# Value matmuls of the two 64-wide heads that share an output block, issued as one interleaved group

A Trainium2 kernel in raw Bass, reviewed for correctness before it was run.

## The reference

~~~python
import math
import jax, jax.numpy as jnp
from jax import lax
import numpy as np
D_MODEL = 1024
BATCH = 1
SEQ = 256
DEPTH = 2
HEAD_DIM = 64
BRANCH_WIDTH = D_MODEL // 2
MIX_WIDTH = 2 * BRANCH_WIDTH
IN_WIDTH = 4 * MIX_WIDTH
N_HEADS_A = BRANCH_WIDTH // (2 * HEAD_DIM)
N_HEADS_B = BRANCH_WIDTH // HEAD_DIM
N_HEADS_C = BRANCH_WIDTH // HEAD_DIM
N_HEADS_D = BRANCH_WIDTH // HEAD_DIM
DIL_PAIRS = ((128, 1), (512, 4), (2048, 16))
MOBA_BLOCK = 256
MOBA_TOPK = 3
MOBA_CHUNK = 32
Q_BLOCK = 128
N_EVEN = (DEPTH + 1) // 2
N_ODD = DEPTH // 2
EPS = 1e-6
NEG_INF = -1e30
kernel_name = 'hybrid_diff_dilated_moba_stickbreak'
def rms_norm(x, w):
    xf = x.astype(jnp.float32)
    y = xf * lax.rsqrt(jnp.mean(xf * xf, axis=-1, keepdims=True) + EPS)
    return (y * w.astype(jnp.float32)).astype(x.dtype)
def alibi_slopes(n):
    return jnp.asarray(np.array([2.0 ** (-8.0 * (h + 1) / n) for h in range(n)], np.float32))
def split_heads(t, n):
    b, s, _ = t.shape
    return t.reshape(b, s, n, -1).transpose(0, 2, 1, 3)
def merge_heads(t):
    b, h, s, d = t.shape
    return t.transpose(0, 2, 1, 3).reshape(b, s, h * d)
def unblock(o):
    nb, b, h, blk, d = o.shape
    return o.transpose(1, 2, 0, 3, 4).reshape(b, h, nb * blk, d)
def diff_attention(q, k, v, q_norm, k_norm, lam, subln, lambda_init):
    b, s, _ = q.shape
    h = N_HEADS_A
    q = rms_norm(q.reshape(b, s, h, 2, HEAD_DIM), q_norm).transpose(0, 2, 3, 1, 4)
    k = rms_norm(k.reshape(b, s, h, 2, HEAD_DIM), k_norm).transpose(0, 2, 3, 1, 4)
    v = split_heads(v, h)
    lam = lam.astype(jnp.float32)
    lam_full = jnp.exp(jnp.sum(lam[0] * lam[1])) - jnp.exp(jnp.sum(lam[2] * lam[3])) + lambda_init
    slopes = alibi_slopes(h)
    scale = HEAD_DIM ** -0.5
    nb = s // Q_BLOCK
    kpos = jnp.arange(s)
    qb = q.reshape(b, h, 2, nb, Q_BLOCK, HEAD_DIM).transpose(3, 0, 1, 2, 4, 5)
    def block(args):
        qblk, i = args
        qpos = i * Q_BLOCK + jnp.arange(Q_BLOCK)
        dist = (qpos[:, None] - kpos[None, :]).astype(jnp.float32)
        bias = jnp.where(dist >= 0, -slopes[:, None, None] * dist, NEG_INF)
        sc = jnp.einsum('bhmqd,bhmkd->bhmqk', qblk, k).astype(jnp.float32) * scale + bias[None, :, None]
        p = jax.nn.softmax(sc, axis=-1)
        attn = p[:, :, 0] - lam_full * p[:, :, 1]
        return jnp.einsum('bhqk,bhkd->bhqd', attn.astype(v.dtype), v)
    o = unblock(lax.map(block, (qb, jnp.arange(nb))))
    o = rms_norm(o, subln) * (1.0 - lambda_init)
    return merge_heads(o)
def dilated_attention(q, k, v, q_norm, k_norm):
    b, s, _ = q.shape
    h = N_HEADS_B
    q = rms_norm(split_heads(q, h), q_norm)
    k = rms_norm(split_heads(k, h), k_norm)
    v = split_heads(v, h)
    slopes = alibi_slopes(h)
    scale = HEAD_DIM ** -0.5
    nb = s // Q_BLOCK
    qb = q.reshape(b, h, nb, Q_BLOCK, HEAD_DIM).transpose(2, 0, 1, 3, 4)
    def block(args):
        qblk, i = args
        qpos = i * Q_BLOCK + jnp.arange(Q_BLOCK)
        maxes, denoms, outs = [], [], []
        for window, dilation in DIL_PAIRS:
            offs = jnp.arange(window // dilation + 1) * dilation
            kidx = qpos[:, None] - offs[None, :]
            valid = kidx >= 0
            kidx = jnp.maximum(kidx, 0)
            kg = jnp.take(k, kidx, axis=2)
            vg = jnp.take(v, kidx, axis=2)
            sc = jnp.einsum('bhqd,bhqwd->bhqw', qblk, kg).astype(jnp.float32) * scale
            sc = sc - slopes[:, None, None] * offs.astype(jnp.float32)
            sc = jnp.where(valid, sc, NEG_INF)
            m = jnp.max(sc, axis=-1, keepdims=True)
            e = jnp.exp(sc - m)
            l = jnp.sum(e, axis=-1, keepdims=True)
            outs.append(jnp.einsum('bhqw,bhqwd->bhqd', (e / l).astype(v.dtype), vg).astype(jnp.float32))
            maxes.append(m)
            denoms.append(l)
        m_all = jnp.stack(maxes)
        wts = jnp.stack(denoms) * jnp.exp(m_all - jnp.max(m_all, axis=0))
        o = jnp.sum(wts * jnp.stack(outs), axis=0) / jnp.sum(wts, axis=0)
        return o.astype(v.dtype)
    return merge_heads(unblock(lax.map(block, (qb, jnp.arange(nb)))))
def moba_attention(q, k, v, q_norm, k_norm):
    b, s, _ = q.shape
    h = N_HEADS_C
    q = rms_norm(split_heads(q, h), q_norm)
    k = rms_norm(split_heads(k, h), k_norm)
    v = split_heads(v, h)
    nkb = -(-s // MOBA_BLOCK)
    pad = nkb * MOBA_BLOCK - s
    k_blk = jnp.pad(k, ((0, 0), (0, 0), (0, pad), (0, 0))).reshape(b, h, nkb, MOBA_BLOCK, HEAD_DIM)
    v_blk = jnp.pad(v, ((0, 0), (0, 0), (0, pad), (0, 0))).reshape(b, h, nkb, MOBA_BLOCK, HEAD_DIM)
    k_mean = jnp.mean(k_blk.astype(jnp.float32), axis=3)
    n_sel = min(MOBA_TOPK, nkb)
    n_keys = n_sel * MOBA_BLOCK
    slopes = alibi_slopes(h)
    scale = HEAD_DIM ** -0.5
    nc = s // MOBA_CHUNK
    qc = q.reshape(b, h, nc, MOBA_CHUNK, HEAD_DIM).transpose(2, 0, 1, 3, 4)
    offs = jnp.arange(MOBA_BLOCK)
    blk_ids = jnp.arange(nkb)
    bi = jnp.arange(b)[:, None, None, None]
    hi = jnp.arange(h)[None, :, None, None]
    def chunk(args):
        qblk, i = args
        qpos = i * MOBA_CHUNK + jnp.arange(MOBA_CHUNK)
        own = (i * MOBA_CHUNK) // MOBA_BLOCK
        gate = jnp.einsum('bhqd,bhnd->bhqn', qblk.astype(jnp.float32), k_mean)
        gate = jnp.where(blk_ids < own, gate, NEG_INF)
        _, sel = lax.top_k(gate, n_sel)
        sel_valid = jnp.repeat(jnp.arange(n_sel) < own, MOBA_BLOCK)
        kg = k_blk[bi, hi, sel].reshape(b, h, MOBA_CHUNK, n_keys, HEAD_DIM)
        vg = v_blk[bi, hi, sel].reshape(b, h, MOBA_CHUNK, n_keys, HEAD_DIM)
        kpos_sel = (sel[..., None] * MOBA_BLOCK + offs).reshape(b, h, MOBA_CHUNK, n_keys)
        dist_sel = (qpos[:, None] - kpos_sel).astype(jnp.float32)
        sc_sel = jnp.einsum('bhqd,bhqnd->bhqn', qblk, kg).astype(jnp.float32) * scale - slopes[:, None, None] * dist_sel
        sc_sel = jnp.where(sel_valid, sc_sel, NEG_INF)
        k_own = lax.dynamic_index_in_dim(k_blk, own, axis=2, keepdims=False)
        v_own = lax.dynamic_index_in_dim(v_blk, own, axis=2, keepdims=False)
        dist_own = (qpos[:, None] - (own * MOBA_BLOCK + offs)[None, :]).astype(jnp.float32)
        sc_own = jnp.einsum('bhqd,bhkd->bhqk', qblk, k_own).astype(jnp.float32) * scale - slopes[:, None, None] * dist_own
        sc_own = jnp.where(dist_own >= 0, sc_own, NEG_INF)
        p = jax.nn.softmax(jnp.concatenate([sc_sel, sc_own], axis=-1), axis=-1).astype(v.dtype)
        return (jnp.einsum('bhqn,bhqnd->bhqd', p[..., :n_keys], vg)
                + jnp.einsum('bhqk,bhkd->bhqd', p[..., n_keys:], v_own))
    return merge_heads(unblock(lax.map(chunk, (qc, jnp.arange(nc)))))
def stick_breaking_attention(q, k, v):
    b, s, _ = q.shape
    h = N_HEADS_D
    q = split_heads(q, h)
    k = split_heads(k, h)
    v = split_heads(v, h)
    scale = HEAD_DIM ** -0.5
    nb = s // Q_BLOCK
    kpos = jnp.arange(s)
    qb = q.reshape(b, h, nb, Q_BLOCK, HEAD_DIM).transpose(2, 0, 1, 3, 4)
    def block(args):
        qblk, i = args
        qpos = i * Q_BLOCK + jnp.arange(Q_BLOCK)
        strict = kpos[None, :] < qpos[:, None]
        z = jnp.einsum('bhqd,bhkd->bhqk', qblk, k).astype(jnp.float32) * scale
        log_keep = jnp.where(strict, jax.nn.log_sigmoid(-z), 0.0)
        log_a = jax.nn.log_sigmoid(z) + lax.cumsum(log_keep, axis=3, reverse=True) - log_keep
        a = jnp.where(strict, jnp.exp(log_a), 0.0)
        return jnp.einsum('bhqk,bhkd->bhqd', a.astype(v.dtype), v)
    return merge_heads(unblock(lax.map(block, (qb, jnp.arange(nb)))))
def setup_inputs(seed: int = 0) -> dict:
    key = jax.random.key(seed)
    ks = jax.random.split(key, 15)
    f32 = jnp.float32
    def nrm(k, shape, sd):
        return jax.random.normal(k, shape, f32) * sd
    return {
        'x': nrm(ks[0], (BATCH, SEQ, D_MODEL), 1.0),
        'c': nrm(ks[1], (BATCH, D_MODEL), 1.0),
        'norm_w': 1.0 + nrm(ks[2], (DEPTH, D_MODEL), 0.02),
        'w_mod': nrm(ks[3], (DEPTH, D_MODEL, 3 * D_MODEL), 0.5 * D_MODEL ** -0.5),
        'b_mod': nrm(ks[4], (DEPTH, 3 * D_MODEL), 0.02),
        'w_in': nrm(ks[5], (DEPTH, D_MODEL, IN_WIDTH), D_MODEL ** -0.5),
        'w_out': nrm(ks[6], (DEPTH, MIX_WIDTH, D_MODEL), MIX_WIDTH ** -0.5),
        'a_q_norm': 1.0 + nrm(ks[7], (N_EVEN, HEAD_DIM), 0.02),
        'a_k_norm': 1.0 + nrm(ks[8], (N_EVEN, HEAD_DIM), 0.02),
        'a_lambda': nrm(ks[9], (N_EVEN, 4, HEAD_DIM), 0.1),
        'a_subln': 1.0 + nrm(ks[10], (N_EVEN, 2 * HEAD_DIM), 0.02),
        'b_q_norm': 1.0 + nrm(ks[11], (N_EVEN, HEAD_DIM), 0.02),
        'b_k_norm': 1.0 + nrm(ks[12], (N_EVEN, HEAD_DIM), 0.02),
        'c_q_norm': 1.0 + nrm(ks[13], (N_ODD, HEAD_DIM), 0.02),
        'c_k_norm': 1.0 + nrm(ks[14], (N_ODD, HEAD_DIM), 0.02),
    }
def reference(x, c, norm_w, w_mod, b_mod, w_in, w_out, a_q_norm, a_k_norm, a_lambda, a_subln,
              b_q_norm, b_k_norm, c_q_norm, c_k_norm):
    c_act = jax.nn.silu(c)
    for layer in range(DEPTH):
        mod = c_act @ w_mod[layer] + b_mod[layer]
        shift, scale, gate = jnp.split(mod, 3, axis=-1)
        hdn = rms_norm(x, norm_w[layer]) * (1.0 + scale[:, None, :]) + shift[:, None, :]
        q1, k1, v1, g1, q2, k2, v2, g2 = jnp.split(hdn @ w_in[layer], 8, axis=-1)
        j = layer // 2
        if layer % 2 == 0:
            lambda_init = 0.8 - 0.6 * math.exp(-0.3 * layer)
            y1 = diff_attention(q1, k1, v1, a_q_norm[j], a_k_norm[j], a_lambda[j], a_subln[j], lambda_init)
            y2 = dilated_attention(q2, k2, v2, b_q_norm[j], b_k_norm[j])
        else:
            y1 = moba_attention(q1, k1, v1, c_q_norm[j], c_k_norm[j])
            y2 = stick_breaking_attention(q2, k2, v2)
        y = jnp.concatenate([y1 * jax.nn.silu(g1), y2 * jax.nn.silu(g2)], axis=-1) @ w_out[layer]
        x = x + gate[:, None, :] * y
    return x
_drawn_inputs = setup_inputs
def setup_inputs(seed=0):
    import zlib
    import numpy as np
    out = dict(_drawn_inputs(seed))
    spreads = {}
    factors = {'norm_w': 8.0,
     'b_mod': 3.503,
     'a_q_norm': 8.0,
     'a_k_norm': 8.0,
     'a_lambda': 8.0,
     'a_subln': 8.0,
     'b_q_norm': 8.0,
     'b_k_norm': 8.0,
     'c_q_norm': 8.0,
     'c_k_norm': 8.0}
    for name, (base, spread) in spreads.items():
        noise = np.random.default_rng([zlib.crc32(name.encode()), seed]).standard_normal(out[name].shape)
        drawn = base * np.exp(spread * noise) if base else spread * noise
        out[name] = __import__('jax').numpy.asarray(drawn.astype(out[name].dtype))
    for name, factor in factors.items():
        out[name] = (out[name] * factor).astype(out[name].dtype)
    return out
~~~

## The kernel before

This version passed the check below.

Parts that the change does not touch are left out, as marked.

~~~python
import math
from contextlib import ExitStack
import concourse.bass as bass
from concourse import mybir
F32 = mybir.dt.float32
F32R = mybir.dt.float32r
BF16 = mybir.dt.bfloat16
ALU = mybir.AluOpType
ACT = mybir.ActivationFunctionType
P = 128
D = 1024
S = 256
LAYERS = 2
KB = D // P
HD = 64
EPS = 1e-6
SCALE = HD ** -0.5
MASKED = 1e30
LAMBDA_INIT = 0.8 - 0.6 * math.exp(-0.3 * 0)
CHUNK = 512
UNIT = 256
KH = KB // 2
RAW = 6
PIECES = 3
AHEAD = 2
MAPW = 384
IN_UNITS = 16
UNITS = 20
SLOTS = 2 * UNITS
CHUNKS = UNITS // 2
ORDER = (1, 0, 2, 5, 4, 6, 3, 7)
K1, Q1, V1, K2, Q2, V2, G1, G2 = range(8)
FIRST_MAP = (11, 23)
FIRST_D = 21
TURN_LAG, PV_LAG = 2, 3
TRI_LAG, PV_LAG_D = 2, 3
MAPS = 24
TURNED = 20
GATE_AT = (26, 28, 30, 32)
SUBLN_AT = (24, 26)
MOD_AT = {(0, 2 + 3 * g // 2): divmod(g, 4) for g in range(24)}
MOD_AT.update({(1, 4 + 2 * g): divmod(24 + g, 4) for g in range(8)})
MOD_SUM_LAG = 2
MOD_SUM_AT = {(layer, h + MOD_SUM_LAG): i for (layer, h), (i, step) in MOD_AT.items() if step == 3}
MOD_PE = (3, 7)
R_C, R_NORM, R_BMOD = 0, KB, KB + LAYERS * KB
R_QK = R_BMOD + LAYERS * 3 * KB
R_SUBLN = R_QK + 6
ROWS = R_SUBLN + 1
C_ID, C_MEAN, C_HEAD, C_MEAN128, C_TRI, C_NEG = (P * i for i in range(6))
C_DIST, C_CAUSAL, C_DIL = (P * 6 + S * i for i in range(3))
C_LATE = 2 * P
CONSTS = P * 6 + S * 3
V_A, V_B, V_GATE = 0, 2 * KB, 4 * KB
V_QK = 6 * KB
V_SUBLN = V_QK + 6
V_CACT = V_SUBLN + 1
V_TMP = V_CACT + KB
V_LAM = V_TMP + 8
V_EPS = V_LAM + 8
V_N = V_EPS + 2
# ... lines 62 to 65 left out
def lo_first(layer, h):
    return h >= 2 * IN_UNITS or h % 2 == 1 and h < 24
def stored_at(h):
    return [h - (SLOTS - 4)] if SLOTS - 4 <= h < SLOTS - 1 else []
def done(n):
    return SLOTS * (n // UNITS) + next(h for h in range(SLOTS) if work(h) == (n % UNITS, 1)) + 1
def maps_at(layer, h, lag=0):
    out = []
# ... lines 74 to 80 left out
def head_of(layer, m):
    if layer == 0 and m < 8:
        return m // 2 if m % 2 else None
    return m - 4 if layer == 0 else 12 + m
def normed(layer, u):
# ... lines 86 to 96 left out
NORMS = norms()
def norm_at(layer, h):
    return [(j, kind, i) for j, (la, hh, kind, i) in enumerate(NORMS) if (la, hh) == (layer, h)]
def freed_by_vector(n):
    u = n % UNITS
    return u // 2 in (G1, G2) or u >= IN_UNITS
def frees(n, vector):
    return sum(freed_by_vector(i) == vector for i in range(n + 1))
SQUARED = [sum(kind != "rms" for _, _, kind, _ in NORMS[:j + 1]) for j in range(len(NORMS))]
UNIT_NORMS = [j for j, (_, _, kind, _) in enumerate(NORMS) if kind == "unit"]
# ... lines 107 to 112 left out
def program(nc, x, w_mod, w_in, w_out, a_lambda, vectors, consts, out):
    with ExitStack() as ctx:
        def sb(name, shape, dt=F32):
            return ctx.enter_context(nc.sbuf_tensor(name, shape, dt))
        def bank(name):
            return ctx.enter_context(nc.psum_tensor(name, [P, 512], F32))
        def sem(name):
            return ctx.enter_context(nc.semaphore(name))
# ... lines 121 to 131 left out
        qT = sb("qT", [P, 2, 4, S])
        val = sb("val", [P, 2, 2, CHUNK])
        n_raw = sb("n_raw", [P, 2, 512])
        n_sq = sb("n_sq", [P, 512])
        part_hi = sb("part_hi", [P, 2 * MAPW], F32R)
        part_lo = sb("part_lo", [P, 2 * MAPW], F32R)
        exact = sb("exact", [P, 4, P], F32R)
        n_y0 = sb("n_y0", [P, 512])
        n_t = sb("n_t", [P, 512])
        logits = sb("logits", [P, 2, 512])
        probs = sb("probs", [P, 3, 512])
        probsT = sb("probsT", [P, 2, 512])
        bias = sb("bias", [P, 2, S])
        lam = logits[:, 0, 0:4 * HD].rearrange("p (i d) -> p i d", i=4)
        acc_v = sb("acc_v", [P, CHUNK])
        acc_g = sb("acc_g", [P, 2, CHUNK])
# ... lines 148 to 158 left out
        sq_hi, sq_lo = part_hi[:, 0:512], part_lo[:, 0:512]
        sp_hi, sp_lo = ([t[:, i * MAPW:(i + 1) * MAPW] for i in range(2)] for t in (part_hi, part_lo))
        x_tok = y[:, :, :].rearrange("p a b -> p (a b)").rearrange("p (t f) -> p t f", t=2)
        out_tok = x_tok
# ... lines 163 to 165 left out
        turned = score[2]
        mixed = bank("mixed")
        final = score + [mixed]
        small = bank("small")
        def bank_of(n):
            u = n % UNITS
            return sumsq if u == IN_UNITS + 1 else proj[u % 2 if u < IN_UNITS + 2 else u - IN_UNITS - 2]
        raw_full = [sem(f"raw_full{i}") for i in range(RAW)]
# ... lines 174 to 190 left out
        half_done = sem("half_done")
        free_act, free_dve = sem("free_act"), sem("free_dve")
        xsq, xsum = sem("xsq"), sem("xsum")
        x_rms, x_normed = sem("x_rms"), sem("x_normed")
# ... lines 195 to 202 left out
        turn_ok, probsT_ok = sem("turn_ok"), sem("probsT_ok")
        pv_ok, y_raw = sem("pv_ok"), sem("y_raw")
        d_abs, d_exp, d_ln, d_sp = (sem(n) for n in ("d_abs", "d_exp", "d_ln", "d_sp"))
        sp_full_hi, sp_ok, d_tri, d_a = (sem(n) for n in ("sp_full_hi", "sp_ok", "d_tri", "d_a"))
        y_ok, y_hi_ok, y_lo_ok = sem("y_ok"), sem("y_hi_ok"), sem("y_lo_ok")
        out_T, out_ok, stored = sem("out_T"), sem("out_ok"), sem("stored")
# ... lines 209 to 236 left out
        def _(sp):
# ... lines 238 to 255 left out
            sp.dma_start(rows[:, :], vectors).then_inc(vec_in, 16)
            sp.dma_start(lam, a_lambda.rearrange("a i d -> a (i d)").broadcast_to([P, 4 * HD])
                         .rearrange("p (i d) -> p i d", i=4)).then_inc(lam_in, 16)
            sp.dma_start(cst[:, 0:C_LATE], consts[:, 0:C_LATE]).then_inc(cst_in, 16)
# ... lines 260 to 270 left out
        def _(act):
# ... lines 272 to 297 left out
            def take_unit(layer, u):
                n = UNITS * layer + u
                group, part = u // 2, u % 2
                b = proj[n % 2]
                act.wait_ge(half_done, done(n))
                if normed(layer, u):
                    r = UNIT_NORMS.index(norm_of[layer, u])
                    if r >= 2:
                        act.wait_ge(norm_ok, UNIT_NORMS[r - 2] + 1)
                    nc.scalar.activation(n_raw[:, r % 2, :], b[:, :], ACT.Copy).then_inc(free_act, 1)
                elif group in (V1, V2):
                    nc.scalar.activation(val[:, int(group == V2), :, part * UNIT:(part + 1) * UNIT],
                                         b[:, :].rearrange("p (t n) -> p t n", t=2), ACT.Copy).then_inc(free_act, 1)
                elif group == K2:
                    nc.scalar.activation(kT[:, 1, 2 * part:2 * part + 2, :],
                                         b[:, :].rearrange("p (a s) -> p a s", a=2), ACT.Copy).then_inc(free_act, 1)
                elif group == Q2:
                    nc.scalar.activation(qT[:, 1, 2 * part:2 * part + 2, :],
                                         b[:, :].rearrange("p (a s) -> p a s", a=2), ACT.Copy,
                                         scale=SCALE).then_inc(free_act, 1)
                else:
                    i = 2 * (group - G1) + part
# ... lines 320 to 331 left out
            def square_x(layer, i):
                if layer:
                    act.wait_ge(free_dve, frees(UNITS * layer - 4 + i, True))
                    act.wait_ge(y_ok, 4 * layer)
                else:
                    act.wait_ge(xT_ok, i + 1)
                nc.scalar.activation(gates[:, 2 * i:2 * i + 2, :], xT[:, 2 * i:2 * i + 2, :], ACT.Square).then_inc(xsq, 1)
            def square_hi(layer, j, kind, i):
                if j > 1:
                    act.wait_ge(ssq_ok, j)
                if kind == "unit":
                    act.wait_ge(free_act, frees(UNITS * layer + i, False))
                    src = n_raw[:, UNIT_NORMS.index(j) % 2, :]
                else:
                    act.wait_ge(y_raw, 2 * i + 2)
                    src = y[:, 2 * i:2 * i + 2, :].rearrange("p a s -> p (a s)")
                nc.scalar.activation(sq_hi, src, ACT.Square).then_inc(sq_hi_ok, 1)
# ... lines 349 to 354 left out
            for layer in range(LAYERS):
# ... lines 356 to 365 left out
                for h in range(SLOTS):
# ... lines 367 to 380 left out
                    for m in maps_at(layer, h, TURN_LAG):
                        t = head_of(layer, m)
                        if t is not None:
                            act.wait_ge(turn_ok, t + 1)
                            if t >= 2:
                                act.wait_ge(pv_ok, t - 1)
                            nc.scalar.activation(probsT[:, t % 2, 0:MAPW], turned[:, 0:MAPW], ACT.Copy).then_inc(probsT_ok, 1)
                    for m in maps_at(layer, h, PV_LAG):
                        t = head_of(layer, m)
                        if t is not None and (layer == 0 and m < 8 or m % 2):
                            blk = m // 2
                            act.wait_ge(pv_ok, t + 1)
                            nc.scalar.activation(y[:, blk, :], mixed[:, 0:S], ACT.Copy).then_inc(y_raw, 1)
                    for m in sticks_at(layer, h, TRI_LAG):
                        act.wait_ge(d_tri, m + 1)
                        act.wait_ge(pv_ok, TURNED + m - 1)
                        nc.scalar.activation(probsT[:, m % 2, 0:MAPW], score[m % 3][:, 0:MAPW], ACT.Exp).then_inc(d_a, 1)
                    for m in sticks_at(layer, h, PV_LAG_D):
                        if m % 2:
                            act.wait_ge(pv_ok, TURNED + m + 1)
                            nc.scalar.activation(y[:, 4 + m // 2, :], mixed[:, 0:S], ACT.Copy).then_inc(y_raw, 1)
                    for m in maps_at(layer, h):
                        M = 16 * layer + m
# ... lines 404 to 406 left out
                        if M >= 3:
                            act.wait_ge(turn_ok, turned_by((M - 3) // 16, (M - 3) % 16))
                        for tile, cs in enumerate((slice(0, P), slice(P, MAPW))):
                            i = nc.scalar.activation(probs[:, M % 3, cs], logits[:, M % 2, cs], ACT.Exp, scale=-1.0,
                                                     bias=stat[:, M % 2, tile:tile + 1],
                                                     accum_out=stat[:, M % 2, 2 + tile:3 + tile])
                        i.then_inc(exp_ok, 1)
                    for m in sticks_at(layer, h):
# ... lines 415 to 417 left out
                        else:
                            act.wait_ge(prob_ok, MAPS)
                        nc.scalar.activation(logits[:, m % 2, 0:MAPW], score[m % 3][:, 0:MAPW], ACT.Abs).then_inc(d_abs, 1)
                        act.wait_ge(d_abs, m + 1)
                        nc.scalar.activation(logits[:, m % 2, 0:MAPW], logits[:, m % 2, 0:MAPW], ACT.Exp, scale=-1.0).then_inc(d_exp, 1)
                        act.wait_ge(d_exp, m + 1)
                        nc.scalar.activation(logits[:, m % 2, 0:MAPW], logits[:, m % 2, 0:MAPW], ACT.Ln, bias=1.0).then_inc(d_ln, 1)
                    if layer < LAYERS - 1 and h > 2 * IN_UNITS and work(h - 1)[1]:
                        square_x(layer + 1, work(h - 1)[0] - IN_UNITS)
# ... lines 427 to 435 left out
        def _(dve):
# ... lines 437 to 448 left out
            for i in range(2):
                j = nc.vector.tensor_tensor_reduce(out=n_t[:, 0:HD], in0=lam[:, 2 * i, :], in1=lam[:, 2 * i + 1, :],
                                                   scale=1.0, scalar=0.0, op0=ALU.mult, op1=ALU.add,
                                                   accum_out=col(V_LAM + i))
# ... lines 453 to 482 left out
            def split_lo(piece):
                dve.wait_ge(hi_done, piece + 1)
                nc.vector.tensor_tensor(w_lo[:, piece % PIECES, :, :], raw_piece(piece),
                                        w_hi[:, piece % PIECES, :, :], ALU.subtract).then_inc(lo_done, 1)
            def refine(j, width, signal=None):
                dve.wait_ge(y0_sq, j + 1)
                nc.vector.scalar_tensor_tensor(out=n_t[:, 0:width], in0=sumsq[:, 0:width], scalar=EPS,
                                               in1=n_t[:, 0:width], op0=ALU.add, op1=ALU.mult).then_inc(nt_ok, 1)
                dve.wait_ge(nt_ok, j + 1)
                i = nc.vector.scalar_tensor_tensor(out=n_t[:, 0:width], in0=n_t[:, 0:width], scalar=-3.0,
                                                   in1=n_y0[:, 0:width], op0=ALU.add, op1=ALU.mult)
                if signal is None:
                    link(i)
                else:
                    i.then_inc(signal, 1)
            dve.wait_ge(vec_c, 2)
            for i in range(4):
                acc = acc_g[:, i % 2, :]
                if i >= 2:
                    dve.wait_ge(mod_T, i - 1)
                blocks = [k for k in range(KB) if k not in MOD_PE]
                for k in blocks:
                    if k % KH == 0:
# ... lines 506 to 517 left out
                    if i == 3 and k == KH - 2:
                        dve.wait_ge(mod_T, 2)
                        take_scale(0, mixed[:, 0:KB]).then_inc(scale_ok, 1)
                if i == 1:
                    refine(0, S, x_rms)
# ... lines 523 to 526 left out
            def norm_unit(j, layer, u):
                refine(j, 512)
                r = UNIT_NORMS.index(j)
                grp, part = u // 6, u % 2
                is_k = u // 2 in (K1, K2)
                w = V_QK + 4 * layer + 2 * grp + is_k
                to = kT if is_k else qT
                nc.vector.scalar_tensor_tensor(
                    out=to[:, grp, 2 * part:2 * part + 2, :],
                    in0=n_raw[:, r % 2, :].rearrange("p (a s) -> p a s", a=2), scalar=col(w),
                    in1=n_t[:, :].rearrange("p (a s) -> p a s", a=2), op0=ALU.mult, op1=ALU.mult).then_inc(norm_ok, 1)
# ... lines 538 to 542 left out
            for layer in range(LAYERS):
# ... lines 544 to 562 left out
                for h in range(SLOTS):
                    u = h // 2
                    n = UNITS * layer + u
                    for j, kind, i in norm_at(layer, h - 1) if h else []:
                        if kind == "unit":
# ... lines 568 to 572 left out
                    if h % 2 == 0 and 2 * G1 < u <= IN_UNITS:
# ... lines 574 to 576 left out
                        nc.vector.tensor_tensor(g, proj[(n - 1) % 2][:, :].rearrange("p (a s) -> p a s", a=2), g,
                                                ALU.mult).then_inc(free_dve, 1)
                        dve.wait_ge(free_dve, frees(n - 1, True))
                    if h >= 2 * IN_UNITS and work(h)[1]:
                        i = work(h)[0] - IN_UNITS
                        dve.wait_ge(half_done, SLOTS * layer + h + 1)
                        for fb in range(2):
                            k = 2 * i + fb
                            s = nc.vector.scalar_tensor_tensor(
                                out=xT[:, k, :], in0=bank_of(UNITS * layer + IN_UNITS + i)[:, fb * S:(fb + 1) * S],
                                scalar=col(V_GATE + KB * layer + k), in1=xT[:, k, :], op0=ALU.mult, op1=ALU.add)
                        s.then_inc(free_dve, 1)
                    for m in maps_at(layer, h):
                        M = 16 * layer + m
                        dve.wait_ge(score_ok, M + 1)
                        dve.wait_ge(bias_ok, M + 1)
                        if M >= 2:
                            dve.wait_ge(exp_ok, M - 1)
                        for tile, (cs, bs) in enumerate(((slice(0, P), slice(P, S)), (slice(P, MAPW), slice(0, S)))):
                            i = nc.vector.tensor_tensor_reduce(
                                out=logits[:, M % 2, cs], in0=score[M % 2][:, cs], in1=bias[:, M % 2, bs],
# ... lines 598 to 600 left out
                    if h in GATE_AT:
                        i = GATE_AT.index(h)
                        ys = y[:, 2 * i:2 * i + 2, :]
                        dve.wait_ge(y_raw, 8 * layer + 2 * i + 2)
                        nc.vector.tensor_tensor(ys, ys, gates[:, 2 * i:2 * i + 2, :], ALU.mult).then_inc(y_ok, 1)
                    if not lo_first(layer, h) and SLOTS * layer + h + AHEAD < SLOTS * LAYERS:
                        split_lo(SLOTS * layer + h + AHEAD)
                    if h % 2 and u < IN_UNITS and u // 2 in (G1, G2):
# ... lines 609 to 632 left out
                    for m in maps_at(layer, h):
                        M = 16 * layer + m
                        dve.wait_ge(exp_ok, M + 1)
                        st = stat[:, M % 2, :]
                        link(nc.vector.reciprocal(st[:, 4:6], st[:, 2:4]))
                        for tile, cs in enumerate((slice(0, P), slice(P, MAPW))):
                            if layer == 0 and m < 8 and m % 2:
                                if tile == 0:
# ... lines 641 to 649 left out
                    for m in sticks_at(layer, h):
# ... lines 651 to 653 left out
                        else:
                            dve.wait_ge(turn_ok, TURNED)
                        nc.vector.scalar_tensor_tensor(
                            out=probs[:, m % 3, 0:MAPW], in0=score[m % 3][:, 0:MAPW], scalar=0.0,
                            in1=logits[:, m % 2, 0:MAPW], op0=ALU.max, op1=ALU.add).then_inc(d_sp, 1)
                    if h in GATE_AT:
                        i = GATE_AT.index(h)
# ... lines 661 to 673 left out
        def _(pool):
            def square(layer, h):
                for j, kind, i in norm_at(layer, h):
                    if kind == "unit":
                        pool.wait_ge(free_act, frees(UNITS * layer + i, False))
                        src = n_raw[:, UNIT_NORMS.index(j) % 2, :]
                    else:
                        pool.wait_ge(y_raw, 2 * i + 2)
                        src = y[:, 2 * i:2 * i + 2, :].rearrange("p a s -> p (a s)")
                    nc.gpsimd.tensor_tensor(n_sq[:, :], src, src, ALU.mult).then_inc(sq_full, 1)
# ... lines 684 to 687 left out
            def split_softplus(m):
# ... lines 689 to 691 left out
                else:
                    pool.wait_ge(ssq_ok, len(NORMS))
                sp = probs[:, m % 3, 0:MAPW]
                nc.gpsimd.tensor_copy(sp_hi[m % 2], sp).then_inc(sp_full_hi, 1)
                pool.wait_ge(sp_full_hi, m + 1)
                nc.gpsimd.tensor_tensor(sp_lo[m % 2], sp, sp_hi[m % 2], ALU.subtract).then_inc(sp_ok, 1)
            def make_bias(layer, m):
                M = 16 * layer + m
# ... lines 700 to 734 left out
                            nc.gpsimd.tensor_scalar(w, w, scalar, 0.0, ALU.mult, ALU.add).then_inc(pool_step, 1)
                            pool.wait_ge(pool_step, 9 * i + 2 * step + 1)
                            nc.gpsimd.tensor_tensor(acc, acc, w, ALU.add).then_inc(pool_step, 1)
                        if step == 3:
                            pool.wait_ge(pool_step, 9 * i + 8)
                            pool.wait_ge(mod_part, 2 * i + 2)
                            nc.gpsimd.tensor_tensor(acc, acc, acc_v[:, :], ALU.add).then_inc(pool_step, 1)
                    for m in sticks_at(layer, h):
                        split_softplus(m)
                if layer < LAYERS - 1:
                    pool.wait_ge(mod_T, 4 + 5)
                    for k in range(1, KB - 2):
                        pool.wait_ge(xsq, 4 * (layer + 1) + k // 2 + 1)
                        so_far = gates[:, 0, :] if k == 1 else x_sum
                        nc.gpsimd.tensor_tensor(x_sum, so_far, gates[:, k, :], ALU.add).then_inc(xsum, 1)
                        pool.wait_ge(xsum, k)
                    pool.wait_ge(ssq_ok, norm_at(layer + 1, -1)[0][0] + 1)
        @block.tensor
        def _(pe):
            def mm(o, a, b, start, stop):
                return nc.tensor.matmul(o, a, b, start=start, stop=stop, skip_group_check=True)
            def mm3(o, a_hi, a_lo, b_hi, b_lo, start, stop):
                mm(o, a_hi, b_hi, start, False)
                mm(o, a_hi, b_lo, False, False)
                return mm(o, a_lo, b_hi, False, stop)
            def mod_columns(acc, sums, start=True):
                for f in range(4):
                    s = mm(sums[:, f:f + 1], acc[:, f * P:(f + 1) * P], v[:, V_EPS + 1:V_EPS + 2], start, True)
                s.then_inc(mod_T, 1)
            def x_mean_squares(layer):
                if layer:
                    pe.wait_ge(nt_ok, norm_at(layer, -1)[0][0])
                    pe.wait_ge(free_dve, frees(UNITS * layer - 3, True))
                    pe.wait_ge(xsum, KB - 3)
                    mm(sumsq[:, 0:S], mean, x_sum, True, False)
                for k in range(KB - 2 if layer else 0, KB):
                    if k % 2 == 0:
                        pe.wait_ge(xsq, 4 * layer + k // 2 + 1)
                    s = mm(sumsq[:, 0:S], mean, gates[:, k, :], k == 0, k == KB - 1)
                s.then_inc(ssq_ok, 1)
            pe.wait_ge(cst_in, 16)
            pe.wait_ge(vec_in, 16)
            nc.tensor.transpose(small[:, P:P + P], rows[:, :], ident).then_inc(cols_T, 1)
            pe.wait_ge(x_in, 16)
            for i in range(4):
                if i >= 2:
                    pe.wait_ge(xT_ok, i - 1)
                for a in range(2):
                    for t in range(2):
                        s = nc.tensor.transpose(proj[i % 2][:, a * S + t * P:a * S + (t + 1) * P],
                                                x_tok[:, t, (2 * i + a) * P:(2 * i + a + 1) * P], ident)
                s.then_inc(xT_T, 1)
            pe.wait_ge(cols_ok, 1)
            pe.wait_ge(vec_c, 2)
            sums = [bank[:, 4 * i:4 * i + 4] for bank in (mixed, small) for i in range(2)]
            for i in range(4):
                for half, k in enumerate(MOD_PE):
                    if half and i:
                        pe.wait_ge(mod_v, 2 * i)
                        mod_columns(acc_g[:, (i - 1) % 2, :], sums[i - 1], start=False)
                    wait_raw(pe, "mod_v", i, half)
                    for f in range(4):
                        j = mm(sums[i][:, f:f + 1], raw_block("mod_v", i, k)[:, f * P:(f + 1) * P],
                               v[:, V_CACT + k:V_CACT + k + 1], i % 2 == 0 and half == 0 and f == 0, False)
                    j.then_inc(mod_pe, 1)
                if i == 0:
                    x_mean_squares(0)
            pe.wait_ge(mod_v, 8)
            mod_columns(acc_g[:, 1, :], sums[3], start=False)
            def mean_squares(j, kind):
                pe.wait_ge(exact_ok, 1)
                if j:
                    pe.wait_ge(nt_ok, j)
                pe.wait_ge(sq_ok, SQUARED[j])
                ones = head_mean_r if kind == "unit" else mean128_r
                mm(sumsq[:, :], ones, sq_hi, True, False)
                mm(sumsq[:, :], ones, sq_lo, False, True).then_inc(ssq_ok, 1)
            def turn(layer, m, t):
                M = 16 * layer + m
                pe.wait_ge(prob_ok, M + 1)
                if t:
                    pe.wait_ge(probsT_ok, t)
                for b in range(3):
                    s = nc.tensor.transpose(turned[:, b * P:(b + 1) * P], probs[:, M % 3, b * P:(b + 1) * P], ident)
                s.then_inc(turn_ok, 1)
            def mix(layer, m, t):
                grp, wide = m // 8, layer == 0 and m < 8
                hh = m % 8
                if wide:
                    o, f = mixed[:, :], slice(P * (hh // 2), P * (hh // 2) + P)
                else:
                    o, f = mixed[HD * (hh % 2):HD * (hh % 2) + HD, :], slice(HD * hh, HD * hh + HD)
                if wide or m % 2 == 0:
                    pe.wait_ge(y_raw, 8 * layer + m // 2)
                mm(o[:, 0:S], val[:, grp, 0, f], probsT[:, t % 2, 0:S], True, False)
                mm(o[:, P:S], val[:, grp, 1, f], probsT[:, t % 2, S:MAPW], False, True).then_inc(pv_ok, 1)
            def scores(layer, m):
                M = 16 * layer + m
                grp, hh = m // 8, m % 8
                if m % 8 == 0:
                    pe.wait_ge(norm_ok, max(j for j in UNIT_NORMS if NORMS[j][0] == layer and NORMS[j][3] // 6 == grp) + 1)
                if m % 2:
                    return
                if M:
                    pe.wait_ge(logit_ok, M)
                pair = [(qT[HD * o:HD * o + HD, grp, hh // 2, :], kT[HD * o:HD * o + HD, grp, hh // 2, :]) for o in range(2)]
                for o, (q, k) in enumerate(pair):
                    mm(score[o][:, 0:P], q[:, 0:P], k[:, 0:P], True, True)
                for o, (q, k) in enumerate(pair):
                    mm(score[o][:, P:MAPW], q[:, P:S], k[:, 0:S], True, True).then_inc(score_ok, 1)
            def stick_logits(m):
                if m == 0:
                    pe.wait_ge(free_act, frees(UNITS + 2 * Q2 + 1, False))
                    pe.wait_ge(masks_ok, 1)
                    pe.wait_ge(logit_ok, MAPS)
                    pe.wait_ge(probsT_ok, TURNED)
                if m >= 3:
                    pe.wait_ge(d_a, m - 2)
                half = slice(HD * (m % 2), HD * (m % 2) + HD)
                q, k = qT[half, 1, m // 2, :], kT[half, 1, m // 2, :]
                mm(score[m % 3][:, 0:S], k[:, 0:P], q[:, 0:S], True, False)
                mm(score[m % 3][:, S:MAPW], k[:, P:S], q[:, P:S], False, False)
                mm(score[m % 3][:, 0:P], mask_id[:, :], mask_tri[:, :], False, False)
                mm(score[m % 3][:, S:MAPW], mask_id[:, :], mask_tri[:, :], False, False).then_inc(score_ok, 1)
            def stick_sums(m):
                pe.wait_ge(sp_ok, m + 1)
                for part in (sp_hi[m % 2], sp_lo[m % 2]):
                    mm(score[m % 3][:, 0:MAPW], tri_r, part, False, False)
                    s = mm(score[m % 3][:, P:S], neg_r, part[:, S:MAPW], False, part is sp_lo[m % 2])
                s.then_inc(d_tri, 1)
            def project(layer, h):
                u, half = work(h)
                n = UNITS * layer + u
                piece = SLOTS * layer + h
                b, wh, wl = bank_of(n), w_hi[:, piece % PIECES, :, :], w_lo[:, piece % PIECES, :, :]
                pe.wait_ge(lo_done, piece + 1)
                if half == 0 and u == IN_UNITS + 1:
                    pe.wait_ge(nt_ok, sum(la <= layer for la, _, _, _ in NORMS))
                elif half == 0 and n >= 2:
                    was = IN_UNITS - 1 + UNITS * layer if u == IN_UNITS + 3 else n - 2
                    if freed_by_vector(was):
                        pe.wait_ge(free_dve, frees(was, True))
                    else:
                        pe.wait_ge(free_act, frees(was, False))
                parts = ((0, 1), (2, 3)) if u in (0, IN_UNITS, IN_UNITS + 1) else ((0, 1, 2, 3),)
                for kks in parts:
                    for side in range(2):
                        o = b[:, side * UNIT:(side + 1) * UNIT]
                        f = slice(side * P, (side + 1) * P)
                        for kk in kks:
                            k = 4 * half + kk
                            start, stop = k == 0 and side == 0, k == KB - 1
                            if u >= IN_UNITS:
                                if u <= IN_UNITS + 1 and side == 0:
                                    pe.wait_ge(y_lo_ok, 4 * layer + k // 2 + 1)
                                s = mm3(o, wh[:, kk, f], wl[:, kk, f], y_hi[:, k, :], y_lo[:, k, :], start, stop)
                            elif u // 2 in (V1, V2):
                                s = mm3(o, h_hi[:, k, f], h_lo[:, k, f], wh[:, kk, :], wl[:, kk, :], start, stop)
                            else:
                                if u == 0 and side == 0:
                                    pe.wait_ge(h_ok, KB * layer + k + 1)
                                s = mm3(o, wh[:, kk, f], wl[:, kk, f], h_hi[:, k, :], h_lo[:, k, :], start, stop)
                s.then_inc(half_done, 1)
            def attend(layer, h):
                for j, kind, _ in norm_at(layer, h):
                    mean_squares(j, kind)
                for m in maps_at(layer, h, TURN_LAG):
                    t = head_of(layer, m)
                    if t is not None:
                        turn(layer, m, t)
                for m in maps_at(layer, h, PV_LAG):
                    t = head_of(layer, m)
                    if t is not None:
                        pe.wait_ge(probsT_ok, t + 1)
                        if m % 8 == (1 if layer == 0 and m < 8 else 0):
                            pe.wait_ge(free_act, frees(UNITS * layer + 2 * (V1 if m < 8 else V2) + 1, False))
                        mix(layer, m, t)
                for m in sticks_at(layer, h, TRI_LAG):
                    stick_sums(m)
                for m in sticks_at(layer, h, PV_LAG_D):
                    pe.wait_ge(d_a, m + 1)
                    if m == 0:
                        pe.wait_ge(free_act, frees(UNITS + 2 * V2 + 1, False))
                    mix(1, 8 + m, TURNED + m)
                for m in maps_at(layer, h):
                    scores(layer, m)
                for m in sticks_at(layer, h):
                    stick_logits(m)
                i = MOD_SUM_AT.get((layer, h))
                if i is not None:
                    pe.wait_ge(pool_step, 9 * (i + 1))
                    pe.wait_ge(mod_ok, 1 if i < 2 else 2 if i < 6 else 3)
                    o = 4 * (4 + i) if i < 2 else 32 + 4 * (i - 2)
                    mod_columns(acc_g[:, i % 2, :], small[:, o:o + 4])
            def turn_x(i):
                pe.wait_ge(free_dve, frees(UNITS * LAYERS - 4 + i, True))
                for t in range(2):
                    for f in range(2):
                        s = nc.tensor.transpose(final[i][:, (2 * t + f) * P:(2 * t + f + 1) * P],
                                                xT[:, 2 * i + f, t * P:(t + 1) * P], ident)
                s.then_inc(out_T, 1)
            for layer in range(LAYERS):
                if layer:
                    x_mean_squares(layer)
                for h in range(SLOTS):
                    if h < 2 * IN_UNITS:
                        project(layer, h)
                        attend(layer, h)
                    else:
                        project(layer, h)
                        attend(layer, h)
                        if layer == LAYERS - 1:
                            for i in stored_at(h):
                                turn_x(i)
            turn_x(3)
def constants():
    import numpy as np
    p, col = np.arange(P)[:, None], np.arange(S)[None, :]
    d = P + p - col
    count = sum(((d % dil == 0) & (d <= window)).astype(int) for window, dil in ((128, 1), (512, 4), (2048, 16)))
    inside = (d >= 0) & (count > 0)
    f = np.arange(P)[None, :]
    parts = [p == f, np.full((P, P), 1.0 / D), (p // HD == f // HD) / HD, np.full((P, P), 1.0 / P),
             -1.0 * (p >= f), np.full((P, P), -1.0),
             d, np.where(d >= 0, 0.0, MASKED), np.where(inside, -np.log(np.maximum(count, 1)), MASKED)]
    return np.concatenate([np.asarray(a, np.float32) for a in parts], axis=1)
def small_vectors(inputs):
    import numpy as np
    rows = [np.reshape(inputs[name], (-1, P)) for name in ("c", "norm_w", "b_mod")]
    rows += [np.concatenate([inputs[f"{g}_{qk}_norm"]] * 2, axis=1) for g in "abc" for qk in "qk"]
    rows += [inputs["a_subln"]]
    used = np.concatenate(rows, axis=0)
    return np.concatenate([used, np.zeros((P - len(used), P), used.dtype)], axis=0)
def kernel(**inputs):
    import numpy as np
    import concourse.bacc as bacc
    from concourse.bass_utils import run_bass_kernel_spmd
    nc = bacc.Bacc("TRN2", target_bir_lowering=False, num_devices=1)
    arrays = {f"in_{name}": np.ascontiguousarray(inputs[name]) for name in ("x", "w_mod", "w_in", "w_out", "a_lambda")}
    arrays["in_vectors"] = small_vectors({name: np.asarray(a) for name, a in inputs.items()})
    arrays["in_constants"] = constants()
    args = [nc.dram_tensor(name, a.shape, mybir.dt.from_np(a.dtype), kind="ExternalInput").ap()
            for name, a in arrays.items()]
    out = nc.dram_tensor("out_x", (1, S, D), F32, kind="ExternalOutput").ap()
    program(nc, *args, out)
    return run_bass_kernel_spmd(nc, [arrays], core_ids=[0]).results[0]["out_x"]
~~~

## The change

Two 64-wide heads share the `mixed` bank, one on partitions 0–63 and one on 64–127. The change holds the even head back until the odd head's probabilities are transposed, then issues all four value matmuls in the order even, odd, even, odd. Neighbouring matmuls then land in different column groups of the array and can overlap. The 128-wide heads of layer 0 keep their own path.

~~~diff
--- before.py
+++ after.py
@@ -821,14 +821,19 @@
                 grp, wide = m // 8, layer == 0 and m < 8
                 hh = m % 8
                 if wide:
                     o, f = mixed[:, :], slice(P * (hh // 2), P * (hh // 2) + P)
-                else:
-                    o, f = mixed[HD * (hh % 2):HD * (hh % 2) + HD, :], slice(HD * hh, HD * hh + HD)
-                if wide or m % 2 == 0:
                     pe.wait_ge(y_raw, 8 * layer + m // 2)
-                mm(o[:, 0:S], val[:, grp, 0, f], probsT[:, t % 2, 0:S], True, False)
-                mm(o[:, P:S], val[:, grp, 1, f], probsT[:, t % 2, S:MAPW], False, True).then_inc(pv_ok, 1)
+                    mm(o[:, 0:S], val[:, grp, 0, f], probsT[:, t % 2, 0:S], True, False)
+                    mm(o[:, P:S], val[:, grp, 1, f], probsT[:, t % 2, S:MAPW], False, True).then_inc(pv_ok, 1)
+                    return
+                pair = [(mixed[HD * i:HD * i + HD, :], slice(HD * (hh - 1 + i), HD * (hh + i)), probsT[:, (t - 1 + i) % 2, :])
+                        for i in range(2)]
+                pe.wait_ge(y_raw, 8 * layer + m // 2)
+                for o, f, pT in pair:
+                    mm(o[:, 0:S], val[:, grp, 0, f], pT[:, 0:S], True, False)
+                for o, f, pT in pair:
+                    mm(o[:, P:S], val[:, grp, 1, f], pT[:, S:MAPW], False, True).then_inc(pv_ok, 1)
             def scores(layer, m):
                 M = 16 * layer + m
                 grp, hh = m // 8, m % 8
                 if m % 8 == 0:
@@ -903,20 +908,21 @@
                     if t is not None:
                         turn(layer, m, t)
                 for m in maps_at(layer, h, PV_LAG):
                     t = head_of(layer, m)
-                    if t is not None:
+                    if t is not None and (layer == 0 and m < 8 or m % 2):
                         pe.wait_ge(probsT_ok, t + 1)
-                        if m % 8 == (1 if layer == 0 and m < 8 else 0):
+                        if m % 8 == 1:
                             pe.wait_ge(free_act, frees(UNITS * layer + 2 * (V1 if m < 8 else V2) + 1, False))
                         mix(layer, m, t)
                 for m in sticks_at(layer, h, TRI_LAG):
                     stick_sums(m)
                 for m in sticks_at(layer, h, PV_LAG_D):
-                    pe.wait_ge(d_a, m + 1)
-                    if m == 0:
-                        pe.wait_ge(free_act, frees(UNITS + 2 * V2 + 1, False))
-                    mix(1, 8 + m, TURNED + m)
+                    if m % 2:
+                        pe.wait_ge(d_a, m + 1)
+                        if m == 1:
+                            pe.wait_ge(free_act, frees(UNITS + 2 * V2 + 1, False))
+                        mix(1, 8 + m, TURNED + m)
                 for m in maps_at(layer, h):
                     scores(layer, m)
                 for m in sticks_at(layer, h):
                     stick_logits(m)
~~~

## The check

The check is the build for the chip, then a run in the instruction-level simulator with its race detector on. The run must end, and the outputs must be finite and agree with the reference within bounds. The ways it can end:

A. it passes
B. a data race: two accesses to the same memory (SBUF, PSUM or DRAM) that nothing orders, a PSUM bank conflict among them
C. a semaphore race: a wait that different increments can meet, or an increment or clear that is not ordered with a wait and can change what the wait sees
D. deadlock or hang: instructions wait on each other for ever, whether the build finds the cycle, the simulator stops, or the run times out
E. NaN or inf turns up in an output or on the way
F. wrong values: finite, but they differ from the reference by more than the check allows
G. a read of memory that was never written or still holds another tile's data, or an access out of bounds
H. the build refuses the kernel: no space, an operand or instruction that the hardware rules do not allow, or a check of the builder such as low-precision accumulation
I. the chip stops the program with an error

## The review, before the run

The hidden `maps_at` is taken as one map per step: group 0 from h=11, group 1 from h=23, sticks from h=21. The three-deep `probs` and the stick waits on `MAPS` and `TURNED` fit that reading.

**Deadlock through `probsT` (two slots).** The even head's value matmul now runs up to one step later.
- ACT's copy of t needs `act.wait_ge(pv_ok, t - 1)`, that is, head t-2 finished.
- For even t, PE's step runs `turn(t)`, which needs `probsT_ok >= t`. It then mixes the pair (t-2, t-1), which also needs only `probsT_ok >= t`, so copy t is not needed.
- That mix releases copy t. The next step's `turn(t+1)` needs copy t, which is now free to run.
- For odd t, copy t needs head t-2, mixed in the PE step before.
- Example t=6 (m=10, turned at h=27): PE does `turn(6)`, then mixes 4 and 5 on `probsT_ok >= 6`. ACT's copy 6 needs `pv_ok >= 5`, which the third matmul gives.
- In that same step ACT already waited for the odd head before copying `y`, so there is no new cycle.

**Sticks.** `stick_sums(k)` precedes the mix of (k-2, k-1) for even k.
- The mix waits `d_a >= k`, which is exp k-1 from the step before.
- Exp k waits `pv_ok >= TURNED + k - 1`, met by the first increment of that pair.
- `stick_logits` afterwards needs `d_a >= k`, already true.

**Counts on `pv_ok`.** Layer 0 gives 4 wide and 8 narrow increments. Layer 1 gives 8 and then 8 for sticks, so the totals before sticks are still 12 and 20. Both pair increments come from PE in head order, so `t + 1` still names the same head.

**`probsT` reuse.** The third matmul is the even head's last read and carries its increment; the fourth does the same for the odd head. Neither slot can be overwritten early. `(t - 1 + i) % 2` gives slots 0 and 1, because narrow t has the parity of m (m-4, 12+m, 20+m).

**`mixed` reuse.** `pe.wait_ge(y_raw, 8 * layer + m // 2)` now runs at odd m, where m//2 equals the even value. It precedes both starts. For m=9 it is 4, for layer 1 m=1 it is 8, and for stick 1 (called as 9) it is 12. Each says the previous block was copied out. ACT reads the bank only after `pv_ok >= t + 1`, so both halves are complete and PE is not writing.

**Written bits.** This is the place that deserves the least trust. Two accumulation groups are now open at once in one bank, and the odd head's start falls between the even head's two matmuls. The Trainium skill's PSUM page puts a start's clearing at the bank times the 32-partition quadrants written, and calls groups in different quadrants independent. The outputs cover quadrants 0–1 and 2–3, so the even head's bits survive and `o[:, P:S]` accumulates. A model that cleared the bank on all partitions would lose the first key block's share for queries 128–255 of every even narrow head.

**Bank conflict between the matmuls.** Both contract over all 128 partitions and differ only in column position. These are column tiles, not row tiles, so sharing a bank is allowed.

**`val` readiness.** `m % 8 == 1` catches the first mix of each map group (m=1, and m=9 in layer 0). The sticks use `m == 1`. Waiting one step later than before is harmless. Rewriting `val` in layer 1 follows ACT's earlier waits on all layer-0 `pv_ok`.

**Indices and shapes.** hh is odd on the narrow path, so `HD * (hh - 1 + i)` picks the even head and then the odd one, on output rows 0–63 and 64–127. Operand shapes are as before: K=128, M=64, N=256 or 128. Only the written columns 0:MAPW of `probsT` are read.

**Numerics.** Each half still does its start and then its accumulation, in the same order and in fp32.

Chances: A 0.92, B 0.01, C 0.01, D 0.02, E 0.005, F 0.025, G 0.005, H 0.004, I 0.001.

Forecast: A.

## The result

The version passed the check. It also gave the right result on a Trainium2 chip.

## An earlier try

An earlier version of this change deadlocked:

~~~text
DeadlockException: Deadlock detected!
simulate(): machine quiescent with 6 timeline(s) still parked — deadlock:
  core 0 I-117: parked on SemWait { wait: SyncWait { sync_type: semaphore, id: 128, ant_name: Some("lo_done"), wait_mode: sem_ge_imm, wait_value: Some(19), wait_reg: None }, receive_overhead_ns: 0 }
  core 0 I-1348: parked on SemWait { wait: SyncWait { sync_type: semaphore, id: 152, ant_name: Some("score_ok"), wait_mode: sem_ge_imm, wait_value: Some(3), wait_reg: None }, receive_overhead_ns: 11 }
  core 0 I-2122: parked on SemWait { wait: SyncWait { sync_type: semaphore, id: 140, ant_name: Some("sq_hi_ok"), wait_mode: sem_ge_imm, wait_value: Some(5), wait_reg: None }, receive_overhead_ns: 35 }
  core 0 I-2124: parked on DeviceAcquire { device: Engine { engine: Pool, component: WAIT_STAGE }, role: OTHER, parts: DeviceParts { mask: 65535, mode: 0 } }
  core 0 I-2911: parked on SemWait { wait: SyncWait { sync_type: semaphore, id: 159, ant_name: Some("y_raw"), wait_mode: sem_ge_imm, wait_value: Some(1), wait_reg: None }, receive_overhead_ns: 12 }
[cut]
~~~

From that version to this one:

~~~diff
--- before.py
+++ after.py
@@ -834,19 +834,18 @@
                 for o, f, pT in pair:
                     mm(o[:, P:S], val[:, grp, 1, f], pT[:, S:MAPW], False, True).then_inc(pv_ok, 1)
             def scores(layer, m):
                 M = 16 * layer + m
                 grp, hh = m // 8, m % 8
                 if m % 8 == 0:
                     pe.wait_ge(norm_ok, max(j for j in UNIT_NORMS if NORMS[j][0] == layer and NORMS[j][3] // 6 == grp) + 1)
                 if m % 2:
                     return
-                pe.wait_ge(y_raw, 8 * layer + m // 2)
                 if M:
                     pe.wait_ge(logit_ok, M)
                 pair = [(qT[HD * o:HD * o + HD, grp, hh // 2, :], kT[HD * o:HD * o + HD, grp, hh // 2, :]) for o in range(2)]
                 for o, (q, k) in enumerate(pair):
                     mm(score[o][:, 0:P], q[:, 0:P], k[:, 0:P], True, True)
                 for o, (q, k) in enumerate(pair):
                     mm(score[o][:, P:MAPW], q[:, P:S], k[:, 0:S], True, True).then_inc(score_ok, 1)
             def stick_logits(m):
                 if m == 0:
~~~

## Which parts matter

Each of these was run through the same check:

- the change without its part at lines 825 to 830 (from `else:`) of the kernel before: deadlocked ("DeadlockException: Deadlock detected! / simulate(): machine quiescent with 15 timeline(s) still parked — deadlock: /   core 0 I-141: parked on SemWait { wait: SyncWait { sync_type: semaphore, id: 128, ant_name: Some("lo_done"), wait_mode: sem_ge_imm, wait_value: Some(31), wait_reg: None }, receive_overhead_ns: 0 }")
- the change without its part at lines 907 to 909 (from `if t is not None:`) of the kernel before: was refused by the build ("AssertionError: matmul output partition dimension mismatch: expected 0 (lhsT free dimension), but got 64 /   line 948, in _: attend(layer, h) /   line 916, in attend: mix(layer, m, t)")
- the change without its part at lines 915 to 918 (from `pe.wait_ge(d_a, m + 1)`) of the kernel before: was refused by the build ("AssertionError: matmul output partition dimension mismatch: expected 0 (lhsT free dimension), but got 64 /   line 947, in _: attend(layer, h) /   line 923, in attend: mix(1, 8 + m, TURNED + m)")

## Why

**Why the earlier try stopped.** It had `pe.wait_ge(y_raw, 8 * layer + m // 2)` in `scores` as well, and this version removes only that line.
- The parked wait `y_raw` >= 1 is, by the printed code, a PE wait, because the other `y_raw` waits printed ask for even counts.
- `score_ok` >= 3 is still missing. `scores(0, 0)` gives 1 and 2 and `scores(0, 2)` gives 3 and 4, so PE stands at `scores(0, 2)`.
- In PE code order the waiter `scores(0, 2)` comes first. The holder, the mix of m=1, comes later, because `PV_LAG` puts it 3 steps after that map's own step. (One map per step is inferred; the body of `maps_at` is left out.)
- `y_raw` 1 comes from ACT after `act.wait_ge(pv_ok, t + 1)`, and that increment comes from this later mix. PE waited for work behind itself.

In this version the wait stands only in `mix`. There it asks for the block before, whose mix is already behind it in PE order.

**The `mixed` bank.** That wait precedes both starts. For m=9 it asks for 4, for layer 1 m=1 for 8, and for the first stick pair for 12: every earlier block has been copied out. Without it no PE wait would name that copy, and the order would hang on ACT's code order behind `probsT_ok` or `d_a` (not run).

**Two groups open in one bank.** The odd head's start falls between the even head's two matmuls. The Trainium skill's PSUM page says that a start clears written-bits over the bank times the quadrants written. The outputs `mixed[HD * i:HD * i + HD, :]` are partitions 0–63 and 64–127, so the even head's bits survive. The same order with both heads in one quadrant would lose the first partial sum (not run). The check and the chip both gave right values.

**Counts on `pv_ok`.** The second loop increments once per head, in head order, so `t + 1` keeps its meaning. The run without the new `mix` body shows the need. The callers then call only odd heads, but the old body increments once per call, and that run deadlocked.
- By the code, the first narrow pair leaves `pv_ok` at 5, and ACT waits for 6 (`t + 1`, t=5).
- The sixth increment belongs to the mix of m=11. In PE order that mix stands after `turn` of t=8, which needs `probsT_ok` 8.
- ACT's copy 7, which would give it, stands behind ACT's own wait.

Only one parked line of that run is printed, so this chain is counted from the code.

**The `probsT` slots.** A pair now holds both slots. ACT's copy of t waits on `pv_ok` >= t-1, which the last read of head t-2 gives. For an even t that follows a narrow pair of its own group (t=6, for example), PE runs `turn(t)` on `probsT_ok` >= t, then mixes (t-2, t-1) on the same count, and only that mix frees copy t. There is no slack. With the mix one step later, `turn(t+1)` would come before it in PE order and wait for copy t, which needs that mix (not run). Increments on the first loop would free a slot before `pT[:, S:MAPW]` is read (not run).

**Callers.** The narrow path is valid only for odd m. With either caller's filter left out, the build refused: "expected 0 (lhsT free dimension), but got 64". With hh=0 the slice is `HD * -1` to 0, which is empty.

**Not settled.** No run shows whether neighbouring matmuls overlap or whether time is saved. No run isolates the written-bit argument.

## On a chip

By the Trainium skill's PSUM page, neither mistaken `has_written` clearing nor wrong sums from colliding row tiles need raise an error, so a simulator pass leaves open whether the silicon keeps the two interleaved groups apart by quadrant. Here the version also gave the right result on a Trainium2 chip, which closes that for the run made; nothing shown speaks of repeated runs or of speed.

## The review in hindsight

The forecast was right. Two steps carried it.

The first was the `probsT` count: "That mix releases copy t. The next step's `turn(t+1)` needs copy t, which is now free to run." It worked with real numbers (t=6, `pv_ok` >= 5) and closed the deadlock that pairing over two slots invites. The review also counted `pv_ok` per head. The run with the old `mix` body confirms that this count is load-bearing.

The second was naming the interleaved starts as the place of least trust and closing it by quadrants rather than by bank: "The outputs cover quadrants 0–1 and 2–3, so the even head's bits survive". The chip result agrees.

The review noted that hh is odd on the narrow path. The two build refusals show what hh=0 does there: an empty slice.

## What to carry to other kernels

When work is delayed so that two items are issued together, recount each semaphore per item and check that a buffer ring as deep as the group is released before the same engine needs it again. Place every reuse wait just before the write it guards, or at least behind the work of the same engine that it depends on: moved to an earlier stage of a pipelined engine, it can wait for work that the same engine issues later. Before two accumulation groups that each use a start are open at once in one PSUM bank on trn2, check that no 32-partition quadrant is touched by both outputs, since a start clears the written-bits of the bank on each quadrant its output touches. A helper that now takes only odd indices needs every caller filtered, or an early return of its own for the others.
